# A change to a kernel

A Trainium2 kernel in raw Bass. Each change is traced through the code before it is run; then its result is given, and at the end why.

## The inputs

From the reference program:

~~~python
D_MODEL = 1024
BATCH = 1
SEQ = 128
DEPTH = 2
DEC_BATCH = 1
DEC_SEQ = 256
PAST_LEN = 128
GRID_W = 64
HEAD_DIM = 64
NA_HEADS = 4
NA_WIDTH = NA_HEADS * HEAD_DIM
NA_WIN_ROWS = 8
NA_WIN_COLS = 16
NA_QBLK_COLS = 16
NA_KBLK_COLS = NA_QBLK_COLS + NA_WIN_COLS
SC_WIDTH = 256
DA_HEADS = 4
DA_DIM = 64
DA_QK_WIDTH = 2 * DA_HEADS * DA_DIM
DA_V_WIDTH = DA_HEADS * 2 * DA_DIM
MIX_WIDTH = NA_WIDTH + SC_WIDTH + DA_V_WIDTH
IN_WIDTH = 3 * NA_WIDTH + 3 * SC_WIDTH + 2 * DA_QK_WIDTH + DA_V_WIDTH
IN_SPLITS = (NA_WIDTH, 2 * NA_WIDTH, 3 * NA_WIDTH,
             3 * NA_WIDTH + SC_WIDTH, 3 * NA_WIDTH + 2 * SC_WIDTH, 3 * NA_WIDTH + 3 * SC_WIDTH,
             3 * NA_WIDTH + 3 * SC_WIDTH + DA_QK_WIDTH, 3 * NA_WIDTH + 3 * SC_WIDTH + 2 * DA_QK_WIDTH)
QBLK = 128
ROPE_BASE = 10000.0
N_EXPERTS = 16
N_EXPERT_GROUPS = 4
EXPERTS_PER_GROUP = N_EXPERTS // N_EXPERT_GROUPS
TOP_K = 2
D_EXPERT = 256
DEEPNORM_ALPHA = (2 * DEPTH) ** 0.25
LN_EPS = 1e-5
def setup_inputs(seed: int = 0) -> dict:
    key = jax.random.key(seed)
    def nrm(i, shape, std):
        return jax.random.normal(jax.random.fold_in(key, i), shape, jnp.float32) * std
    D = D_MODEL
    return {
        "x_prompt": nrm(0, (BATCH, SEQ, D), 1.0),
        "x_sample": nrm(1, (DEC_BATCH, DEC_SEQ, D), 1.0),
        "cache_na_k": nrm(2, (DEC_BATCH, DEPTH, PAST_LEN, NA_HEADS, HEAD_DIM), 1.0),
        "cache_na_v": nrm(3, (DEC_BATCH, DEPTH, PAST_LEN, NA_HEADS, HEAD_DIM), 1.0),
        "cache_da_k": nrm(4, (DEC_BATCH, DEPTH, PAST_LEN, 2 * DA_HEADS, DA_DIM), 1.0),
        "cache_da_v": nrm(5, (DEC_BATCH, DEPTH, PAST_LEN, DA_HEADS, 2 * DA_DIM), 1.0),
        "c": nrm(6, (DEC_BATCH, D), 1.0),
        "c_ctx": nrm(7, (D,), 1.0),
        "w_mod": nrm(8, (DEPTH, D, 6 * D), 0.5 * D ** -0.5),
        "b_mod": nrm(9, (DEPTH, 6 * D), 0.02),
        "w_in": nrm(10, (DEPTH, D, IN_WIDTH), D ** -0.5),
        "na_rel_bias": nrm(11, (DEPTH, NA_HEADS, 2 * NA_WIN_ROWS - 1, 2 * NA_WIN_COLS - 1), 0.1),
        "sc_conv_w": nrm(12, (DEPTH, 3, SC_WIDTH), 3 ** -0.5),
        "sc_conv_b": nrm(13, (DEPTH, SC_WIDTH), 0.02),
        "da_lambda": nrm(14, (DEPTH, 4, DA_DIM), 0.1),
        "da_norm_g": 1.0 + nrm(15, (DEPTH, 2 * DA_DIM), 0.02),
        "w_out": nrm(16, (DEPTH, MIX_WIDTH, D), DEEPNORM_BETA * MIX_WIDTH ** -0.5),
        "ln1_g": 1.0 + nrm(17, (DEPTH, D), 0.02),
        "ln1_b": nrm(18, (DEPTH, D), 0.02),
        "w_router": nrm(19, (D, N_EXPERTS), D ** -0.5),
        "b_router": nrm(20, (N_EXPERTS,), 0.01),
        "moe_w1": nrm(21, (DEPTH, N_EXPERTS, D, D_EXPERT), D ** -0.5),
        "moe_w3": nrm(22, (DEPTH, N_EXPERTS, D, D_EXPERT), D ** -0.5),
        "moe_w2": nrm(23, (DEPTH, N_EXPERTS, D_EXPERT, D), DEEPNORM_BETA * D_EXPERT ** -0.5),
        "ln2_g": 1.0 + nrm(24, (DEPTH, D), 0.02),
        "ln2_b": nrm(25, (DEPTH, D), 0.02),
    }
def setup_inputs(seed=0):
    import zlib
    import numpy as np
    out = dict(_drawn_inputs(seed))
    spreads = {}
    factors = {'cache_na_k': 7.546,
     'cache_na_v': 6.631,
     'na_rel_bias': 64.0,
     'sc_conv_b': 30.94,
     'da_lambda': 4.216,
     'da_norm_g': 28.77,
     'b_router': 2.704}
    for name, (base, spread) in spreads.items():
        noise = np.random.default_rng([zlib.crc32(name.encode()), seed]).standard_normal(out[name].shape)
        drawn = base * np.exp(spread * noise) if base else spread * noise
        out[name] = __import__('jax').numpy.asarray(drawn.astype(out[name].dtype))
    for name, factor in factors.items():
        out[name] = (out[name] * factor).astype(out[name].dtype)
    return out
~~~

## The kernel

This version passes the check below. Parts that the changes do not touch are left out, as marked.

~~~python
from contextlib import ExitStack
import numpy as np
import concourse.bass as bass
from concourse import mybir
ALU = mybir.AluOpType
ACT = mybir.ActivationFunctionType
AX = mybir.AxisListType
F32 = mybir.dt.float32
BF16 = mybir.dt.bfloat16
U32 = mybir.dt.uint32
P = 128
D = 1024
KC = D // P
DEPTH = 2
TILES = 3
# ... lines 16 to 19 left out
NA_HEADS = 4
DH = 64
E = 16
GROUPS = 4
DE = 256
HALF = 64
PAIRS = E // 2
BLOCKS = (2 * T // HALF + E - 1 + T // HALF) // 2
EXPERT = 6144
UP = 4096
BUFS = 4
# ... lines 31 to 38 left out
T_FIRST, T_ACTIVE, T_COUNT, T_START, T_LAST, T_NONE, T_BLOCKS, T_WHO = 0, 1, 2, 3, 11, 12, 13, 21
STAGES = PAIRS + 1
# ... lines 41 to 47 left out
V_COL = {"dav": 0, "nav": 512}
# ... lines 49 to 52 left out
SLOT_BANK = {"A": 0, "B": 2, "C": 4, "D": 6, "E": 7}
STEPS = [("da", h, t) for h in range(DA_HEADS) for t in range(TILES)] + \
        [("na", h, t) for h in range(NA_HEADS) for t in range(TILES)]
# ... lines 56 to 63 stand in the diff
            jobs.append((("proj", proj), "BCA"[proj % 3]))
            proj += 1
            if piece in ("dak", "daq"):
                if proj >= 2:
# ... lines 68 to 74 stand in the diff
        if i + 2 < N_STEPS:
            jobs.append((("score", i + 2), "ABC"[(i + 2) % 3]))
# ... lines 77 to 91 left out
    turn, plan = {s: 0 for s in SLOT_BANK}, {}
    for name, slot in jobs:
        assert name not in plan, name
        plan[name] = (slot, turn[slot])
        turn[slot] += 1
    return plan, turn
def hybrid_step_kernel(nc, walls, experts_in, x_in, cond_in, cache_in, bias_in, conv_in, lam_in, lamc_in, gain_in,
                       ln_in, router_in, brouter_in, bmod_in, bmod1_in, const_in,
                       y_prompt, y_sample, new_na_k, new_na_v, new_da_k, new_da_v):
    plan, turns = psum_plan()
# ... lines 102 to 104 left out
    with ExitStack() as ctx:
        def sb(name, shape, dt=F32):
            return ctx.enter_context(nc.sbuf_tensor(name, shape, dt))
        def sem(name):
            return ctx.enter_context(nc.semaphore(name))
        big = sb("big", [P, RING * ITEM + 2 * TILES * D + 4608])
        ring = big[:, 0:RING * ITEM].rearrange("p (s n) -> p s n", s=RING)
        expert_w = big[:, 0:BUFS * EXPERT]
# ... lines 113 to 119 left out
        cache = sb("cache", [P, 1536])
        bias = attn[:, 0:1536].rearrange("p (h s c) -> p h s c", h=NA_HEADS, s=6)
# ... lines 122 to 125 left out
        ln_b = sb("ln_b", [P, 2, D])
        wide = sb("wide", [P, 1280])
        mrow = sb("mrow", [P, 4, 256])
        bmod1 = sb("bmod1", [P, DEPTH, 2, KC])
        modT = sb("modT", [P, 2, 2, KC])
# ... lines 131 to 133 left out
        lamv = sb("lamv", [P, 4, 64])
        lamc = sb("lamc", [P, 2])
        lams = sb("lams", [P, 8])
# ... lines 137 to 142 left out
        kout = cache[:, 0:768]
# ... lines 144 to 149 left out
        mxs = sb("mxs", [P, 3, 2])
# ... lines 151 to 159 stand in the diff
        sel = v_sb[:, :, :].rearrange("p a b -> p (a b)").bitcast(BF16)[:, 0:2 * TILES * P]\
# ... lines 161 to 167 left out
        tabu = sb("tabu", [P, 37], U32)
        gates = sb("gates", [P, 2, TILES])
# ... lines 170 to 176 left out
        xn = act_a
        h2 = shared[:, 0:3072].rearrange("p (t d) -> p t d", t=TILES)
        mix = tail[:, 0:TILES * D].rearrange("p (c t) -> p c t", c=8)
        hT = act_b.rearrange("p (k t) -> p k t", k=KC)
        kT = shared[:, 0:3072].rearrange("p (c t) -> p c t", c=6)
# ... lines 182 to 188 left out
        fetched = [shared[:, 1024 * i:1024 * i + 1024] for i in range(6)]
        arrived = [sem(f"arrived{s}") for s in range(RING)]
        ring_free = sem("ring_free")
        full = {s: sem(f"full_{s}") for s in SLOT_BANK}
# ... lines 193 to 209 stand in the diff
        max_ready, prob_ready, av_done = sem("max_ready"), sem("prob_ready"), sem("av_done")
        ms_ready, rms_ready, on_ready, mix_sc = sem("ms_ready"), sem("rms_ready"), sem("on_ready"), sem("mix_sc")
# ... lines 212 to 218 stand in the diff
        xT_full, xT_ready, up_full, up_exp, hid_ready, hidT_full, hidT_ready, down_full, yo_ready, yo_stored = (
            sem(n) for n in ("xT_full", "xT_ready", "up_full", "up_exp", "hid_ready", "hidT_full", "hidT_ready",
                             "down_full", "yo_ready", "yo_stored"))
        filled = sem("filled")
        silu_step = sem("silu_step")
        pick_in = [sem(f"pick_in{i}") for i in range(6)]
        x_out = sem("x_out")
        def bank(name, n=1):
            b = SLOT_BANK[plan[name][0]]
            return psum[:, b:b + n, :] if n > 1 else psum[:, b, :]
        def claim(eng, L, name):
            slot, turn = plan[name]
            eng.wait_ge(free[slot], L * turns[slot] + turn + 1)
        def produced(ins, name):
            ins.then_inc(full[plan[name][0]], 1)
        def await_product(eng, L, name):
            slot, turn = plan[name]
            eng.wait_ge(full[slot], L * turns[slot] + turn + 1)
        def read_out(ins, name):
            ins.then_inc(free[plan[name][0]], 1)
# ... lines 239 to 241 left out
        def before_last(L):
            return L.with_bounds(min_val=0, max_val=DEPTH - 2)
# ... lines 244 to 248 left out
            def link(ins):
                at[0] += 1
                ins.then_inc(done, 1)
                eng.wait_ge(done, at[0])
# ... lines 253 to 257 left out
        passed = {e: sem(f"passed_{e}") for e in ("sp", "pe", "act", "pool")}
        def stop_here(eng, name):
            eng.sem_inc(passed[name], 1)
        block = ctx.enter_context(nc.Block())
        @block.sync
        def _(sp):
            for s in range(RING):
                sp.dma_start(ring[:, s, :], walls[s]).then_inc(arrived[s], 16)
            with sp.Fori(0, DEPTH) as L:
# ... lines 267 to 278 left out
                with sp.If(L < DEPTH - 1):
                    fill(before_last(L), NEXT0 // RING)
                sp.wait_ge(table_ready, L + 1)
# ... lines 282 to 304 stand in the diff
                pe.wait_ge(arrived[j % RING], (L * (ITEMS // RING) + (j // RING + 2)) * 16)
                return ring[:, j % RING, :]
            def transposes(name, n, src):
                out = bank(name, 2).rearrange("p a b -> p (a b)") if n > 4 else bank(name)
                for k in range(n):
                    ins = pe.transpose(out[:, k * P:(k + 1) * P], src(k), ident)
                produced(ins, name)
# ... lines 312 to 415 left out
            def router_T(L, t):
                pe.wait_ge(h2_ready, 3 * L + t + 1)
                claim(pe, L, ("h2T", t))
                transposes(("h2T", t), KC, lambda k: h2[:, t, :].rearrange("p (a k) -> p a k", k=KC)[:, :, k])
# ... lines 420 to 433 left out
            def up(L, i, w):
                pe.wait_ge(xT_ready, i + L + 1)
                pe.wait_ge(hid_ready, i)
                for k in range(KC):
                    for h in range(2):
                        ins = pe.matmul(psD[HALF * h:HALF * h + HALF, :],
                                        xT[:, k * P + HALF * h:k * P + HALF * h + HALF],
                                        w[h][:, 2 * DE * k:2 * DE * k + 2 * DE],
                                        start=(k == 0), stop=(k == KC - 1), skip_group_check=True)
                ins.then_inc(up_full, 1)
# ... lines 444 to 459 left out
            def buffers(odd):
                return [expert_w[:, q * EXPERT:(q + 1) * EXPERT] for q in (2 * odd, 2 * odd + 1)]
            def stage(L, two, odd):
                w, last_w = buffers(odd), buffers(1 - odd)
                load = lambda at, low, high: pe.value_load(tabu[0:1, bass.ds(two * 2 + (at + odd), 1)], min_val=low, max_val=high)
# ... lines 465 to 488 stand in the diff
                pe.sem_inc(s, 1)
            pe.wait_ge(cond_ready, 2)
            first_mods(first_item)
            pe.wait_ge(const_in_s, 80)
# ... lines 493 to 503 stand in the diff
                    await_read(pe, L, ("hT", t))
                proj = 0
                for n, (piece, half_n) in enumerate(PIECES):
                    w = item(L, W_IN0 + n).rearrange("p (k n) -> p k n", k=KC)
                    jobs = TILES if piece in V_COL else 2
                    for j in range(jobs):
# ... lines 510 to 524 left out
                        if piece in ("dak", "daq"):
                            if proj >= 2:
# ... lines 527 to 532 stand in the diff
                transposes("kout", 6, lambda c: kT[:, c, 0:P])
# ... lines 534 to 552 left out
                with pe.If(L < DEPTH - 1):
# ... lines 554 to 569 stand in the diff
                place = bank("place")
# ... lines 571 to 587 left out
                first = pe.value_load(tabu[0:1, T_FIRST:T_FIRST + 1], min_val=1, max_val=BLOCKS * DEPTH + 1)
                tokens_T(L, first)
                with pe.Fori(0, PAIRS // 2) as two:
                    for odd in range(2):
                        stage(L, two, odd)
# ... lines 593 to 598 stand in the diff
        @block.scalar
# ... lines 600 to 607 stand in the diff
            for t in range(TILES):
                act.dma_start(x[:, t, :], x_in[t]).then_inc(x_in_s, 16)
# ... lines 610 to 615 left out
            act.activation(conds[:, 0, :, :], condv[:, :, :], ACT.Exp, scale=-1.0).then_inc(cond_exp, 1)
            for s in (xT_ready, up_exp, hidT_ready):
                act.sem_inc(s, 1)
# ... lines 619 to 635 stand in the diff
                        name = ("proj", proj)
                        await_product(act, L, name)
# ... lines 638 to 642 left out
                        else:
                            ins = act.activation(qT[:, QCH[piece] + 2 * half_n + j, :], bank(name)[:, 0:T], copy,
# ... lines 645 to 650 stand in the diff
                act.dma_start(new_da_k[L], kout[:, 0:512]).then_inc(state_out, 16)
                act.dma_start(new_na_k[L], kout[:, 512:768]).then_inc(state_out, 16)
                act.dma_start(new_da_v[L], v_sb[:, 0, 0:512]).then_inc(state_out, 16)
                act.dma_start(new_na_v[L], v_sb[:, 0, 512:768]).then_inc(state_out, 16)
# ... lines 655 to 708 left out
                def h2T_out(t):
                    name = ("h2T", t)
                    await_product(act, L, name)
                    read_out(act.activation(hT[:, :, t * P:(t + 1) * P],
                                            bank(name, 2).rearrange("p a (b q) -> p (a b) q", q=P), copy), name)
                    act.wait_ge(h2_ready, 3 * L + t + 1)
                    act.dma_start(h2_d[t * P:(t + 1) * P, :], h2[:, t, :]).then_inc(h2_stored, 16)
                def logit_exps(t):
                    name = ("logit", t)
                    await_product(act, L, name)
                    read_out(act.activation(rt[:, 0, t * E:(t + 1) * E], bank(name)[:, 0:E], ACT.Exp, scale=-1.0), name)
                def post_norm(t):
                    normalise(L, 3 + 2 * t, x[:, t, :], x[:, t, :])
                def pre_norm(t):
                    normalise(L, 4 + 2 * t, x[:, t, :], h2[:, t, :])
                post_norm(0)
# ... lines 725 to 737 stand in the diff
                first = act.value_load(tabu[0:1, T_FIRST:T_FIRST + 1], min_val=1, max_val=BLOCKS * DEPTH + 1)
# ... lines 739 to 761 left out
                with act.If(count > 1):
                    with act.Fori(1, count) as j:
                        up_exps(first + j)
                        tokens_out(first + j + 1)
# ... lines 766 to 773 stand in the diff
            act.wait_ge(x_out, 48)
            act.wait_ge(state_out, 64 * DEPTH + 16)
        @block.vector
        def _(dve):
            restart, link = chain(dve, dve_done)
            tt, ts, stt = dve.tensor_tensor, dve.tensor_scalar, dve.scalar_tensor_tensor
            def norm_stats(L, n, src):
                for half_n in range(2):
# ... lines 782 to 787 stand in the diff
                    dve.wait_ge(bmod_in_s, 64 * (L + 1))
                await_product(dve, L, name)
                link(tt(mrow[:, v - 2, :], bank(name)[:, 0:256], mrow[:, v - 2, :], ALU.add))
                dve.sem_inc(free[plan[name][0]], 1)
# ... lines 792 to 802 left out
            link(ts(conds[:, 1, :, :], conds[:, 0, :, :], 1.0, None, ALU.add))
# ... lines 804 to 809 stand in the diff
            dve.tensor_copy(constb[:, 2 * P:3 * P], wide[:, P:2 * P]).then_inc(constb_ready, 1)
# ... lines 811 to 815 left out
            def first_mods_out(layer, b):
# ... lines 817 to 823 left out
                dve.wait_ge(mod1_biased, layer + 1)
# ... lines 825 to 849 stand in the diff
                    src = (kT[:, c, :] if c < 4 else qT[:, c - 4, :])[:, P:P + LAT]
# ... lines 851 to 929 left out
                def gain_bias(t):
                    link(tt(x[:, t, :], x[:, t, :], ln_b[:, 0, :], ALU.mult))
                    link(tt(x[:, t, :], x[:, t, :], ln_b[:, 1, :], ALU.add))
                    dve.sem_inc(gained, 1)
                def first_residual(t):
                    name = ("y", t)
                    await_product(dve, L, name)
                    ins = tt(wide[:, 0:D], bank(name, 2).rearrange("p a b -> p (a b)"), gate_b[:, min(t, 1), :], ALU.mult)
                    read_out(ins, name)
                    await_read(dve, L, name)
# ... lines 940 to 950 stand in the diff
                first_residual(0)
                first_gain(0)
                dve.wait_ge(mod2_in, 16 * (L + 1))
# ... lines 954 to 966 stand in the diff
                def v44(n):
# ... lines 968 to 1046 left out
                t16 = lambda n: rt[:, n, :].rearrange("p (t e) -> p t e", t=TILES)
# ... lines 1048 to 1052 left out
                for a, who in ((0, 14), (1, 13)):
                    link(tt(v16(3), v16(0), v16(who), ALU.mult))
# ... lines 1055 to 1062 stand in the diff
                link(dve.tensor_reduce(st[:, 14:20], over, AX.X, ALU.add))
                link(stt(st[:, 8:14], st[:, 14:20], float(HALF), st[:, 8:14], ALU.mult, ALU.add))
# ... lines 1065 to 1077 left out
                for part in range(2):
                    for t in range(TILES):
                        ins = ts(where[:, t::TILES, part, :], blk[:, t::TILES, :],
# ... lines 1081 to 1086 stand in the diff
                read_out(tt(gidx[:, :], src[:, 0:COLS], pair[:, 0, 0:COLS], ALU.add), "index")
                first = dve.value_load(tabu[0:1, T_FIRST:T_FIRST + 1], min_val=1, max_val=BLOCKS * DEPTH + 1)
                count = dve.value_load(tabu[0:1, T_COUNT:T_COUNT + 1], min_val=1, max_val=BLOCKS)
                with dve.Fori(0, count) as j:
# ... lines 1091 to 1098 left out
                    dve.wait_ge(hidT_full, i)
# ... lines 1100 to 1154 stand in the diff
                with pool.If(L < 1):
                    pool.wait_ge(ln_in_s, 16)
# ... lines 1157 to 1180 left out
                first = pool.value_load(tabu[0:1, T_FIRST:T_FIRST + 1], min_val=1, max_val=BLOCKS * DEPTH + 1)
                count = pool.value_load(tabu[0:1, T_COUNT:T_COUNT + 1], min_val=1, max_val=BLOCKS)
                with pool.Fori(0, count + 1) as j:
# ... lines 1184 to 1186 left out
                    pool.wait_ge(gcol_ready, i + 1)
# ... lines 1188 to 1193 stand in the diff
                for t in range(TILES):
                    for a in range(2):
# ... lines 1196 to 1208 stand in the diff
    c[:, C_ID:C_ID + P] = np.eye(P)
# ... lines 1210 to 1236 left out
    up = np.concatenate([w1.reshape(DEPTH, E, P, KC, DE), w3.reshape(DEPTH, E, P, KC, DE)], axis=4)
# ... lines 1238 to 1270 left out
    cache = np.concatenate([a(cache_da_k)[0].reshape(DEPTH, P, 512), a(cache_na_k)[0].reshape(DEPTH, P, 256),
                            a(cache_da_v)[0].reshape(DEPTH, P, 512), a(cache_na_v)[0].reshape(DEPTH, P, 256)], axis=2)
    conv = np.concatenate([a(sc_conv_w), a(sc_conv_b)[:, None]], axis=1).reshape(DEPTH, 4, 2, P).transpose(0, 3, 2, 1)
    lam_init = [0.8 - 0.6 * math.exp(-0.3 * l) for l in range(DEPTH)]
    ins = {
        "weights": _weights(a(w_mod), a(w_in), a(w_out)),
        "experts": _experts(a(moe_w1), a(moe_w3), a(moe_w2)),
        "x": np.concatenate([a(x_prompt)[0], a(x_sample)[0]]).reshape(TILES, P, D),
        "cond": np.stack([a(c_ctx), a(c)[0]]).reshape(2, P, KC).transpose(1, 0, 2),
        "cache": cache,
# ... lines 1281 to 1292 left out
    ins = {k: np.ascontiguousarray(v) for k, v in ins.items()}
# ... lines 1294 to 1303 left out
~~~

## The check

Each version is built for the chip and then run in the instruction-level simulator with its race detector on. The run must end, and the outputs must be finite and agree with the reference within bounds. A version can fail by a data race, a semaphore race, a deadlock, NaN or inf, wrong values, a read of memory that it has not written, or a refusal by the build. The simulator fills memory that was never written with NaN and refuses most reads of bytes that still belong to an earlier tile. The race detector takes semaphore waits and drains, with what follows from them, as order. Queue order serves between TensorE's matmuls and transposes, except in the row-tile case below; on another engine it does not order a compute instruction's write after an earlier compute instruction's read, whatever the distance. It also counts as data races, when nothing orders them, two engines on one PSUM bank and 32-partition quadrant, reads included; two matmuls from different row tiles of one tiling mode into one bank and quadrant; and two Pool instructions in which different Q7 cores both read or both write the same 16 partitions, the cores being counted from each operand's start partition. A wait on an engine's compute instruction covers its earlier compute instructions. Most reads of SBUF or PSUM bytes last written under another tensor's name are refused, padding included.

## Change 1, to the kernel above

~~~diff
--- before.py
+++ after.py
@@ -56,8 +56,7 @@
 N_STEPS = len(STEPS)
 MIX_DELAY = 4
 def psum_plan():
-    jobs = [("cacheT", "A")]
-    jobs += [(("hT", t), "BCA"[t]) for t in range(TILES)]
+    jobs = [(("hT", t), "BCA"[t]) for t in range(TILES)]
     proj = 0
     for piece, half in PIECES:
         for j in range(TILES if piece in V_COL else 2):
@@ -68,7 +67,7 @@
                     jobs.append((("rope", proj - 2), "DE"[proj % 2]))
             elif proj == 9:
                 jobs.append((("rope", 7), "DE"[1]))
-    jobs.append(("kout", "B"))
+    jobs += [("cacheT", "C"), ("kout", "B")]
     jobs += [(("score", 0), "A"), (("score", 1), "B")]
     mixes = 0
     for i, (kind, h, t) in enumerate(STEPS):
@@ -151,9 +150,9 @@
         rsum = sb("rsum", [P, 3, 2])
         rinv = sb("rinv", [P, 3, 4])
         msr = sb("msr", [P, 4, TILES])
-        stats = sb("stats", [P, 3, 2, 6])
-        mv = sb("mv", [P, 3, 2])
-        lnv = sb("lnv", [P, 3, 4])
+        stats = sb("stats", [P, 6, 2, 6])
+        mv = sb("mv", [P, 6, 2])
+        lnv = sb("lnv", [P, 6, 3])
         half = sb("half", [P, 4])
         rt = sb("rt", [P, 16, TILES * E])
         pair = wide[:, 0:1024].rearrange("p (b n) -> p b n", b=2)
@@ -193,17 +192,19 @@
         free = {s: sem(f"free_{s}") for s in SLOT_BANK}
         dve_done, act_done, pool_done = sem("dve_done"), sem("act_done"), sem("pool_done")
         cond_in_s, const_in_s, x_in_s, layer_in_s = sem("cond_in"), sem("const_in"), sem("x_in"), sem("layer_in")
-        bmod_in_s = sem("bmod_in")
+        bmod_in_s, layer_bias_in = sem("bmod_in"), sem("layer_bias_in")
         ln_in_s = sem("ln_in")
         cond_exp, cond_ready = sem("cond_exp"), sem("cond_ready")
         constb_ready = sem("constb_ready")
         lam_dot, lam_exp = sem("lam_dot"), sem("lam_exp")
         stats_ready, rstd_ready, xn_ready = sem("stats_ready"), sem("rstd_ready"), sem("xn_ready")
+        pre_mv, pre_rstd, pre_xn = sem("pre_mv"), sem("pre_rstd"), sem("pre_xn")
         gained = sem("gained")
         mrow_ready, mod_stored = sem("mrow_ready"), sem("mod_stored")
         mod1_full, mod1_rows, mod1T_full, mod1_biased, mod1_ready = (
             sem(n) for n in ("mod1_full", "mod1_rows", "mod1T_full", "mod1_biased", "mod1_ready"))
         gate1_in, mod2_in, gate2_in = sem("gate1_in"), sem("mod2_in"), sem("gate2_in")
+        hT_second = sem("hT_second")
         roped = sem("roped")
         kout_ready, state_out = sem("kout_ready"), sem("state_out")
         bias_ready = sem("bias_ready")
@@ -212,7 +213,9 @@
         h2_ready, h2_stored = sem("h2_ready"), sem("h2_stored")
         mask_ready, sel_ready, sidx_ready = sem("mask_ready"), sem("sel_ready"), sem("sidx_ready")
         table_ready = sem("table_ready")
+        gates_ready, first_gated = sem("gates_ready"), sem("first_gated")
         pair_done = sem("pair_done")
+        up_used = sem("up_used")
         up_in = [sem(f"up_in{q}") for q in range(BUFS)]
         down_in = [sem(f"down_in{q}") for q in range(BUFS)]
         xg_in, gcol_ready = sem("xg_in"), sem("gcol_ready")
@@ -282,23 +285,30 @@
                 stop_here(sp, "sp")
                 active = sp.value_load(tabu[0:1, T_ACTIVE:T_ACTIVE + 1], min_val=1, max_val=E)
                 first = sp.value_load(tabu[0:1, T_FIRST:T_FIRST + 1], min_val=1, max_val=BLOCKS * DEPTH + 1)
-                for r in range(E):
-                    q = r % BUFS
-                    if r == 2:
-                        sp.wait_ge(xg_in, (first + L) * 16)
-                        stop_here(sp, "sp")
-                    if r >= BUFS:
-                        sp.wait_ge(pair_done, L * STAGES + ((r - BUFS) // 2 + 3))
-                        stop_here(sp, "sp")
-                    with sp.If(active > r - r % 2):
-                        who = sp.value_load(tabu[0:1, T_WHO + r:T_WHO + r + 1], min_val=0, max_val=E - 1)
-                        sp.dma_start(expert_w[:, q * EXPERT:q * EXPERT + UP], experts_in[L * E + who, :, 0:UP])\
-                            .then_inc(up_in[q], 16)
-                        sp.dma_start(expert_w[:, q * EXPERT + UP:(q + 1) * EXPERT], experts_in[L * E + who, :, UP:EXPERT])\
-                            .then_inc(down_in[q], 16)
+                for m in range(PAIRS):
+                    buffers = [(2 * m + h) % BUFS for h in range(2)]
+                    if m > 1:
+                        sp.wait_ge(up_used, L * PAIRS + (m - 1))
+                    stop_here(sp, "sp")
+                    with sp.If(active > 2 * m):
+                        who = [sp.value_load(tabu[0:1, T_WHO + 2 * m + h:T_WHO + 2 * m + h + 1], min_val=0, max_val=E - 1)
+                               for h in range(2)]
+                        for h, q in enumerate(buffers):
+                            sp.dma_start(expert_w[:, q * EXPERT:q * EXPERT + UP], experts_in[L * E + who[h], :, 0:UP])\
+                                .then_inc(up_in[q], 16)
+                        if m == 0:
+                            sp.wait_ge(xg_in, (first + L) * 16)
+                        if m > 1:
+                            sp.wait_ge(pair_done, L * STAGES + (m + 1))
+                        for h, q in enumerate(buffers):
+                            sp.dma_start(expert_w[:, q * EXPERT + UP:(q + 1) * EXPERT], experts_in[L * E + who[h], :, UP:EXPERT])\
+                                .then_inc(down_in[q], 16)
                     with sp.Else():
-                        sp.sem_inc(up_in[q], 16)
-                        sp.sem_inc(down_in[q], 16)
+                        if m > 1:
+                            sp.wait_ge(pair_done, L * STAGES + (m + 1))
+                        for q in buffers:
+                            sp.sem_inc(up_in[q], 16)
+                            sp.sem_inc(down_in[q], 16)
         @block.tensor
         def _(pe):
             def item(L, j):
@@ -465,24 +475,30 @@
                 start = load(T_START, 1, BLOCKS * DEPTH + 1)
                 blocks = load(T_BLOCKS, 0, T // HALF)
                 before = load(T_BLOCKS - 1, 0, T // HALF)
+                for h in range(2):
+                    pe.wait_ge(up_in[2 * odd + h], (L * (E // BUFS) + two + 1) * 16)
+                with pe.If(blocks > 0):
+                    up(L, start, w)
                 with pe.If(before > 0):
+                    for h in range(2):
+                        pe.wait_ge(down_in[2 * (1 - odd) + h], (L * (E // BUFS) + two + odd) * 16)
                     for n in range(2):
                         down(start, last_w, n)
                 pe.drain().then_inc(pair_done, 1)
-                for weights_in in (up_in, down_in):
-                    for h in range(2):
-                        pe.wait_ge(weights_in[2 * odd + h], (L * (E // BUFS) + two + 1) * 16)
                 with pe.If(blocks > 0):
-                    up(L, start, w)
                     tokens_T(L, start + 1)
                     hidden_T(start)
                     with pe.If(blocks > 1):
+                        for h in range(2):
+                            pe.wait_ge(down_in[2 * odd + h], (L * (E // BUFS) + two + 1) * 16)
+                        stop_here(pe, "pe")
                         with pe.Fori(1, blocks) as j:
                             up(L, start + j, w)
                             down(start + j, w, 0)
                             tokens_T(L, start + j + 1)
                             down(start + j, w, 1)
                             hidden_T(start + j)
+                pe.drain().then_inc(up_used, 1)
             for s in SLOT_BANK:
                 pe.sem_inc(free[s], 1)
             for s in (pair_done, xT_full, up_full, hidT_full, down_full):
@@ -493,11 +509,8 @@
             first_mods_T(0)
             pe.wait_ge(constb_ready, 4)
             with pe.Fori(0, DEPTH) as L:
-                pe.wait_ge(layer_in_s, (L + 1) * 16 * 6)
-                claim(pe, L, "cacheT")
-                transposes("cacheT", 6, lambda c: cache[:, c * P:(c + 1) * P])
                 for t in range(TILES):
-                    pe.wait_ge(xn_ready, 12 * L + t + 1)
+                    pe.wait_ge(pre_xn, 3 * L + t + 1)
                     claim(pe, L, ("hT", t))
                     transposes(("hT", t), KC, lambda k: xn[:, t, :].rearrange("p (a k) -> p a k", k=KC)[:, :, k])
                 for t in range(TILES):
@@ -527,6 +540,9 @@
                                 rope(L, proj - 2)
                         elif proj == 9:
                             rope(L, 7)
+                pe.wait_ge(layer_in_s, (L + 1) * 16 * 5)
+                claim(pe, L, "cacheT")
+                transposes("cacheT", 6, lambda c: cache[:, c * P:(c + 1) * P])
                 for n in (9, 10, 11):
                     await_read(pe, L, ("proj", n))
                 claim(pe, L, "kout")
@@ -554,16 +570,16 @@
                     claim(pe, L, ("logit", 0))
                     first_mods(lambda j: item(L, NEXT0 + j))
                 router_T(L, 0)
+                router_T(L, 1)
                 with pe.If(L < DEPTH - 1):
                     claim(pe, L, ("logit", 1))
                     first_mods_T(L + 1)
                 router(L, 0)
-                router_T(L, 1)
+                router_T(L, 2)
                 with pe.If(L < DEPTH - 1):
                     pe.wait_ge(mod1_ready, L + 2)
                     stop_here(pe, "pe")
                 router(L, 1)
-                router_T(L, 2)
                 router(L, 2)
                 pe.wait_ge(mask_ready, L + 1)
                 claim(pe, L, "place")
@@ -593,6 +609,8 @@
                 end = pe.value_load(tabu[0:1, T_LAST:T_LAST + 1], min_val=2, max_val=BLOCKS * DEPTH + 1)
                 before = pe.value_load(tabu[0:1, T_BLOCKS + PAIRS - 1:T_BLOCKS + PAIRS], min_val=0, max_val=T // HALF)
                 with pe.If(before > 0):
+                    for h in range(2):
+                        pe.wait_ge(down_in[2 + h], (L + 1) * (E // BUFS) * 16)
                     for n in range(2):
                         down(end, buffers(1), n)
                 pe.drain().then_inc(pair_done, 1)
@@ -600,8 +618,12 @@
         def _(act):
             restart, link = chain(act, act_done)
             copy = ACT.Copy
+            def pre_normalise(layer, t):
+                act.wait_ge(pre_rstd, 3 * layer + t + 1)
+                act.activation(xn[:, t, :], x[:, t, :], ACT.Identity, scale=lnv[:, 3 + t, 1:2],
+                               bias=lnv[:, 3 + t, 2:3]).then_inc(pre_xn, 1)
             def normalise(L, n, src, dst):
-                act.wait_ge(rstd_ready, 12 * L + n + 1)
+                act.wait_ge(rstd_ready, 9 * L + n - 2)
                 act.activation(dst, src, ACT.Identity, scale=lnv[:, n % 3, 1:2],
                                bias=lnv[:, n % 3, 2:3]).then_inc(xn_ready, 1)
             act.dma_start(condv[:, :, :], cond_in).then_inc(cond_in_s, 16)
@@ -619,17 +641,20 @@
             act.sem_inc(yo_ready, 2)
             act.sem_inc(yo_stored, 32)
             act.sem_inc(state_out, 16)
+            for t in range(TILES):
+                pre_normalise(0, t)
             with act.Fori(0, DEPTH) as L:
                 restart()
+                act.wait_ge(mod1_ready, L + 1)
                 for t in range(TILES):
-                    normalise(L, t, x[:, t, :], xn[:, t, :])
-                    if t == 0:
-                        await_product(act, L, "cacheT")
-                        read_out(act.activation(kT[:, :, 384:512],
-                                                bank("cacheT", 2).rearrange("p a b -> p (a b)")[:, 0:768]
-                                                .rearrange("p (c t) -> p c t", c=6), copy), "cacheT")
-                act.wait_ge(lam_dot, 2 * L + 2)
-                act.activation(lams[:, 2:4], lams[:, 0:2], ACT.Exp).then_inc(lam_exp, 1)
+                    name = ("hT", t)
+                    await_product(act, L, name)
+                    c = min(t, 1)
+                    for k in range(KC // 2, KC):
+                        ins = act.activation(hT[:, k, t * P:(t + 1) * P],
+                                             bank(name, 2).rearrange("p a b -> p (a b)")[:, k * P:(k + 1) * P],
+                                             ACT.Identity, scale=modT[:, c, 1, k:k + 1], bias=modT[:, c, 0, k:k + 1])
+                    ins.then_inc(hT_second, 1)
                 proj = 0
                 for piece, half_n in PIECES:
                     for j in range(TILES if piece in V_COL else 2):
@@ -645,6 +670,11 @@
                                                  scale=SCALE if piece in ("daq", "naq") else 1.0)
                         read_out(ins, name)
                         proj += 1
+                act.wait_ge(lam_dot, 2 * L + 2)
+                act.activation(lams[:, 2:4], lams[:, 0:2], ACT.Exp).then_inc(lam_exp, 1)
+                await_product(act, L, "cacheT")
+                read_out(act.activation(kT[:, :, 384:512], bank("cacheT", 2).rearrange("p a b -> p (a b)")[:, 0:768]
+                                        .rearrange("p (c t) -> p c t", c=6), copy), "cacheT")
                 await_product(act, L, "kout")
                 read_out(act.activation(kout[:, :], bank("kout", 2).rearrange("p a b -> p (a b)")[:, 0:768], copy), "kout")
                 await_read(act, L, "kout")
@@ -725,13 +755,13 @@
                 pre_norm(0)
                 post_norm(1)
                 pre_norm(1)
+                post_norm(2)
                 h2T_out(0)
-                post_norm(2)
-                logit_exps(0)
                 h2T_out(1)
                 pre_norm(2)
+                logit_exps(0)
+                h2T_out(2)
                 logit_exps(1)
-                h2T_out(2)
                 logit_exps(2)
                 act.wait_ge(table_ready, L + 1)
                 stop_here(act, "act")
@@ -766,8 +796,16 @@
                         block_out(first + j, j - 1)
                         hidden_out(first + j)
                 block_out(first + count, count - 1)
+                act.wait_ge(gates_ready, L + 1)
                 for t in range(TILES):
-                    normalise(L, 9 + t, x[:, t, :], x[:, t, :])
+                    act.wait_ge(pick_in[2 * t], 16 * (L + 1))
+                    act.activation(fetched[2 * t], fetched[2 * t], copy, scale=gates[:, 0, t:t + 1]).then_inc(first_gated, 1)
+                normalise(L, 9, x[:, 0, :], x[:, 0, :])
+                normalise(L, 10, x[:, 1, :], x[:, 1, :])
+                normalise(L, 11, x[:, 2, :], x[:, 2, :])
+                with act.If(L < DEPTH - 1):
+                    for t in range(TILES):
+                        pre_normalise(L + 1, t)
             for t in range(TILES):
                 act.wait_ge(gained, 6 * (DEPTH - 1) + 3 + t + 2)
                 act.dma_start(y_prompt if t == 0 else y_sample[(t - 1) * P:t * P, :], x[:, t, :]).then_inc(x_out, 16)
@@ -782,6 +820,11 @@
                     ins = dve.bn_stats(stats[:, n % 3, half_n, :], src[:, 512 * half_n:512 * half_n + 512])
                     link(ins)
                 dve.bn_aggr(mv[:, n % 3, :], stats[:, n % 3, :, :].rearrange("p a b -> p (a b)")).then_inc(stats_ready, 1)
+            def pre_stats(t):
+                for half_n in range(2):
+                    ins = dve.bn_stats(stats[:, 3 + t, half_n, :], x[:, t, 512 * half_n:512 * half_n + 512])
+                    link(ins)
+                dve.bn_aggr(mv[:, 3 + t, :], stats[:, 3 + t, :, :].rearrange("p a b -> p (a b)")).then_inc(pre_mv, 1)
             def mod_out(L, v):
                 name = ("mod", v)
                 if v == 2:
@@ -804,6 +847,9 @@
             link(dve.reciprocal(conds[:, 0, :, :], conds[:, 1, :, :]))
             tt(condT[:, :, 0:2], condv[:, :, :].rearrange("p c k -> p k c"),
                conds[:, 0, :, :].rearrange("p c k -> p k c"), ALU.mult).then_inc(cond_ready, 1)
+            dve.wait_ge(x_in_s, 48)
+            for t in range(TILES):
+                pre_stats(t)
             dve.wait_ge(const_in_s, 80)
             dve.tensor_copy(constb[:, 0:P], wide[:, 0:P]).then_inc(constb_ready, 1)
             dve.memset(constb[:, P:2 * P], 1.0).then_inc(constb_ready, 1)
@@ -825,25 +871,24 @@
                 ts(modT[:, :, 1, :], modT[:, :, 1, :], 1.0, None, ALU.add).then_inc(mod1_ready, 1)
             first_mods_rows(0)
             first_mods_out(0, bmod1[:, 0, :, :])
-            dve.wait_ge(x_in_s, 48)
             with dve.Fori(0, DEPTH) as L:
                 restart()
-                for t in range(TILES):
-                    dve.wait_ge(gained, 6 * L + 1) if t == 0 else None
-                    norm_stats(L, t, x[:, t, :])
-                dve.wait_ge(layer_in_s, (L + 1) * 16 * 6)
-                link(tt(wide[:, 0:128].rearrange("p (a b) -> p a b", a=2), lamv[:, 0:3:2, :], lamv[:, 1:4:2, :], ALU.mult))
-                for a in range(2):
-                    dve.tensor_reduce(lams[:, a:a + 1], wide[:, 64 * a:64 * a + 64], AX.X, ALU.add).then_inc(lam_dot, 1)
                 dve.wait_ge(mod1_ready, L + 1)
                 for t in range(TILES):
                     name = ("hT", t)
                     await_product(dve, L, name)
                     c = min(t, 1)
-                    for k in range(KC):
+                    for k in range(KC // 2):
                         ins = ts(hT[:, k, t * P:(t + 1) * P], bank(name, 2).rearrange("p a b -> p (a b)")[:, k * P:(k + 1) * P],
                                  modT[:, c, 1, k:k + 1], modT[:, c, 0, k:k + 1], ALU.mult, ALU.add)
-                    read_out(ins, name)
+                    link(ins)
+                    dve.wait_ge(hT_second, 3 * L + t + 1)
+                    dve.sem_inc(free[plan[name][0]], 1)
+                dve.wait_ge(layer_in_s, (L + 1) * 16 * 5)
+                link(tt(wide[:, 0:128].rearrange("p (a b) -> p a b", a=2), lamv[:, 0:3:2, :], lamv[:, 1:4:2, :], ALU.mult))
+                for a in range(2):
+                    dve.tensor_reduce(lams[:, a:a + 1], wide[:, 64 * a:64 * a + 64], AX.X, ALU.add).then_inc(lam_dot, 1)
+                dve.wait_ge(lam_dot, 2 * L + 2)
                 for c in range(8):
                     name = ("rope", c)
                     await_product(dve, L, name)
@@ -940,11 +985,11 @@
                     residual(t, wide[:, 0:D])
                     norm_stats(L, 3 + 2 * t, x[:, t, :])
                 def first_gain(t):
-                    dve.wait_ge(xn_ready, 12 * L + 4 + 2 * t)
+                    dve.wait_ge(xn_ready, 9 * L + 1 + 2 * t)
                     gain_bias(t)
                     norm_stats(L, 4 + 2 * t, x[:, t, :])
                 def modulate(t):
-                    dve.wait_ge(xn_ready, 12 * L + 5 + 2 * t)
+                    dve.wait_ge(xn_ready, 9 * L + 2 + 2 * t)
                     link(stt(h2[:, t, :], mod2_b[:, min(t, 1), 1, :], 1.0, h2[:, t, :], ALU.add, ALU.mult))
                     tt(h2[:, t, :], h2[:, t, :], mod2_b[:, min(t, 1), 0, :], ALU.add).then_inc(h2_ready, 1)
                 dve.wait_ge(ln_in_s, (2 * L + 1) * 16)
@@ -954,13 +999,12 @@
                 modulate(0)
                 first_residual(1)
                 first_gain(1)
+                first_residual(2)
+                modulate(1)
+                first_gain(2)
                 with dve.If(L < DEPTH - 1):
                     first_mods_rows(L + 1)
-                first_residual(2)
-                modulate(1)
-                with dve.If(L < DEPTH - 1):
                     first_mods_out(L + 1, bmod1[:, bass.ds(before_last(L) + 1, 1), :, :].rearrange("p u v k -> p (u v) k"))
-                first_gain(2)
                 modulate(2)
                 def v16(n):
                     return rt[:, n, :]
@@ -1055,8 +1099,6 @@
                     link(dve.tensor_reduce(st[:, 8 + 3 * a:11 + 3 * a], t16(3), AX.X, ALU.add))
                     link(tt(v16(3), v16(10), v16(who), ALU.mult))
                     link(dve.tensor_reduce(st[:, 14 + 3 * a:17 + 3 * a], t16(3), AX.X, ALU.add))
-                    link(tt(v16(3), v16(9), v16(who), ALU.mult))
-                    link(dve.tensor_reduce(gates[:, a, :], t16(3), AX.X, ALU.add))
                 over = pair[:, 0, 0:30].rearrange("p (c j) -> p c j", c=6)
                 link(tt(over, cols(st[:, 14:20], 5),
                         const[:, C_HALF + 1:C_HALF + 6].rearrange("p (u j) -> p u j", u=1).broadcast_to([P, 6, 5]), ALU.is_ge))
@@ -1081,6 +1123,10 @@
                                  const[:, C_TOK + 2 * t + part:C_TOK + 2 * t + part + 1], None, ALU.mult)
                 link(ins)
                 dve.sem_inc(sel_ready, 1)
+                for a, who in ((0, 14), (1, 13)):
+                    link(tt(v16(3), v16(9), v16(who), ALU.mult))
+                    link(dve.tensor_reduce(gates[:, a, :], t16(3), AX.X, ALU.add))
+                dve.sem_inc(gates_ready, 1)
                 await_product(dve, L, "index")
                 src = bank("index")[:, 0:2 * COLS]
                 link(dve.tensor_copy(pair[:, 0, 0:COLS], src[:, COLS:2 * COLS]))
@@ -1100,55 +1146,58 @@
                     tt(hid, silu, psD[:, DE:2 * DE], ALU.mult).then_inc(hid_ready, 1)
                 def combine(t):
                     a, b = fetched[2 * t], fetched[2 * t + 1]
-                    dve.wait_ge(pick_in[2 * t], 16 * (L + 1))
+                    dve.wait_ge(first_gated, 3 * L + t + 1)
                     dve.wait_ge(pick_in[2 * t + 1], 16 * (L + 1))
-                    link(ts(a, a, gates[:, 0, t:t + 1], None, ALU.mult))
                     link(stt(a, b, gates[:, 1, t:t + 1], a, ALU.mult, ALU.add))
                     link(tt(a, a, gate_b[:, min(t, 1), :], ALU.mult))
                     residual(t, a)
                     norm_stats(L, 9 + t, x[:, t, :])
-                def second_gain(t):
-                    dve.wait_ge(xn_ready, 12 * L + 10 + t)
-                    gain_bias(t)
                 dve.wait_ge(gate2_in, 16 * (L + 1))
                 dve.wait_ge(ln_in_s, (2 * L + 2) * 16)
                 combine(0)
                 combine(1)
-                second_gain(0)
                 combine(2)
-                second_gain(1)
-                second_gain(2)
+                dve.wait_ge(gained, 6 * L + 5)
+                pre_stats(0)
+                for t in (1, 2):
+                    dve.wait_ge(xn_ready, 9 * L + 7 + t)
+                    gain_bias(t)
+                    pre_stats(t)
         @block.gpsimd
         def _(pool):
             restart, link = chain(pool, pool_done)
             def rstd(L, n):
-                pool.wait_ge(stats_ready, 12 * L + n + 1)
-                b = n % 3
+                pool.wait_ge(stats_ready, 9 * L + n - 2)
+                reciprocal_root(n % 3, rstd_ready)
+            def pre_rstd_of(layer, t):
+                pool.wait_ge(pre_mv, 3 * layer + t + 1)
+                reciprocal_root(3 + t, pre_rstd)
+            def reciprocal_root(b, done):
                 link(pool.tensor_tensor(lnv[:, b, 0:1], mv[:, b, 1:2], half[:, 3:4], ALU.add))
                 link(pool.tensor_tensor(lnv[:, b, 1:2], lnv[:, b, 0:1], half[:, 0:1], ALU.pow))
                 pool.tensor_scalar(lnv[:, b, 2:3], mv[:, b, 0:1], lnv[:, b, 1:2], -1.0, ALU.mult, ALU.mult)\
-                    .then_inc(rstd_ready, 1)
+                    .then_inc(done, 1)
             def layer_loads(l):
                 pool.dma_start(cache[:, :], cache_in[l]).then_inc(layer_in_s, 16)
                 pool.dma_start(convp[:, :, :], conv_in[l]).then_inc(layer_in_s, 16)
                 pool.dma_start(lamv[:, :, :], lam_in[l].partition_broadcast(P)).then_inc(layer_in_s, 16)
                 pool.dma_start(lamc[:, :], lamc_in[l].partition_broadcast(P)).then_inc(layer_in_s, 16)
                 pool.dma_start(gain[:, :], gain_in[l].partition_broadcast(P)).then_inc(layer_in_s, 16)
-                pool.dma_start(bias[:, :, :, :], bias_in[l]).then_inc(layer_in_s, 16)
                 for g in range(4):
                     pool.dma_start(mrow[32 * g:32 * g + 32, :, :], bmod_in[l, g].partition_broadcast(32)).then_inc(bmod_in_s, 16)
             pool.wait_ge(cond_ready, 1)
+            for t in range(TILES):
+                pre_rstd_of(0, t)
+            layer_loads(0)
             pool.wait_ge(const_in_s, 80)
-            layer_loads(0)
+            pool.dma_start(bias[:, :, :, :], bias_in[0]).then_inc(layer_bias_in, 16)
             pool.sem_inc(gcol_ready, 1)
             with pool.Fori(0, DEPTH) as L:
                 restart()
                 pool.wait_ge(gained, 6 * L + 1)
                 stop_here(pool, "pool")
                 pool.dma_start(ln_b[:, :, :], ln_in[L, 0:2].partition_broadcast(P)).then_inc(ln_in_s, 16)
-                for t in range(TILES):
-                    rstd(L, t)
-                pool.wait_ge(layer_in_s, (L + 1) * 16 * 6)
+                pool.wait_ge(layer_bias_in, (L + 1) * 16)
                 flat = bias[:, :, :, :].rearrange("p h s c -> p (h s) c")
                 pool.tensor_tensor(flat, flat, const[:, C_MASK:C_MASK + GRID_W].rearrange("p (u c) -> p u c", u=1)
                                    .broadcast_to([P, 6 * NA_HEADS, GRID_W]), ALU.add).then_inc(bias_ready, 1)
@@ -1188,6 +1237,10 @@
                     stop_here(pool, "pool")
                     pool.indirect_dma_start(xg, None, h2_d[:, :],
                                             bass.IndirectOffsetOnAxis(gcol[:, 0:1], 0)).then_inc(xg_in, 16)
+                with pool.If(L < DEPTH - 1):
+                    pool.wait_ge(state_out, 64 * (L + 1) + 16)
+                    stop_here(pool, "pool")
+                    layer_loads(before_last(L) + 1)
                 pool.wait_ge(xT_ready, first + count + L + 1)
                 pool.wait_ge(yo_stored, (first + count) * 16 + 16)
                 stop_here(pool, "pool")
@@ -1196,13 +1249,19 @@
                         pool.indirect_dma_start(fetched[2 * t + a], None, moe_d[:, :],
                                                 bass.IndirectOffsetOnAxis(ridx[:, a, t:t + 1], 0))\
                             .then_inc(pick_in[2 * t + a], 16)
+                pool.wait_ge(ln_in_s, (2 * L + 2) * 16)
+                rstd(L, 9)
+                pool.wait_ge(xn_ready, 9 * L + 7)
+                link(pool.tensor_tensor(x[:, 0, :], x[:, 0, :], ln_b[:, 0, :], ALU.mult))
+                pool.tensor_tensor(x[:, 0, :], x[:, 0, :], ln_b[:, 1, :], ALU.add).then_inc(gained, 1)
+                rstd(L, 10)
+                rstd(L, 11)
+                for t in range(TILES):
+                    pre_rstd_of(L + 1, t)
                 with pool.If(L < DEPTH - 1):
-                    pool.wait_ge(state_out, 64 * (L + 1) + 16)
                     pool.wait_ge(pair_done, (L + 1) * STAGES + 1)
                     stop_here(pool, "pool")
-                    layer_loads(before_last(L) + 1)
-                for t in range(TILES):
-                    rstd(L, 9 + t)
+                    pool.dma_start(bias[:, :, :, :], bias_in[before_last(L) + 1]).then_inc(layer_bias_in, 16)
 def _constants():
     c = np.zeros((P, N_CONST), np.float32)
     p = np.arange(P)
~~~

### Trace

1. Inventory in diff order.
 - `psum_plan`: `cacheT` moves from slot A, first, to slot C, after the projections.
 - `stats`, `mv`, `lnv`: six rows each, `lnv` rows now 3 wide.
 - New semaphores: `layer_bias_in`, `pre_mv`, `pre_rstd`, `pre_xn`, `hT_second`, `gates_ready`, `first_gated`, `up_used`.
 - SP: expert loads by pair; up half behind `up_used`, down half behind `pair_done`.
 - PE stage: `up` before the previous pair's `down`, separate `down_in` waits, drain to `up_used`.
 - PE layer: `pre_xn`, late `cacheT`, `router_T` reordered.
 - ACT: `pre_normalise`, half of the hT evacuation, later lambda exp and `cacheT`, gate multiply on `fetched`.
 - DVE: `pre_stats`, half hT, `gates` computed later, mods moved after `first_gain(2)`.
 - Pool: earlier `layer_loads`, later bias load, gain of x tile 0.

2. Do ACT and DVE collide on the hT bank? `transposes` writes k at column 128k of two banks. DVE takes k=0..3, columns 0..511, the first bank. ACT takes k=4..7, columns 512..1023, the second. Their `hT` destinations are disjoint too. DVE links its last op, waits `hT_second` at `3*L+t+1`, and only then increments `free`, so PE's claim covers both readers. ACT reads `modT` after `mod1_ready >= L+1`, and DVE's next rewrite follows its `hT_second` waits. Closed.

3. Is `cacheT` numbered and covered in its new place? PE issues the projections, then `cacheT` on C (banks 4 and 5), then `kout` on B, which is the plan's order. Its first wait is `layer_in_s` at 80(L+1); the remaining loads per layer are cache, conv, lamv, lamc and gain, five times 16. ACT overwrites `cache[:, 0:768]` through `kout` only after the kout product, behind the cacheT transposes in PE order.
 The old waits on projections 9 to 11 covered ACT's cacheT copy; they no longer do. Score 0 is head 0, tile 0, the prompt, on slot A. Score 1, a sample tile, claims B after ACT's kout read, which follows the cacheT copy. Columns 384:512 are the cache keys, which the prompt tile should not need; the score lines are left out.

4. Pre-normalisation counts. DVE gives `pre_mv` 3 at startup and 3 per layer: 3, 6, 9. Pool waits 1..3, then 4..6 at L=0 and 7..9 at L=1. `pre_rstd` matches. ACT gives `pre_xn` 3 at startup and 3 at the end of L=0; PE waits 1..3, then 4..6. Initially Pool reads `half` after `cond_ready >= 1` and a DVE `pre_mv`; the writer of `half` is left out. Rows 3..5 of `lnv` are used up to index 2, which fits width 3.

5. Nine normalisations per layer. For n=3..11, `9*L+n-2` gives 1..9. ACT's order is 3, 4, 5, 6, 7, 8, then 9, 10, 11. `first_gain` waits 1, 3, 5 and `modulate` 2, 4, 6. Pool waits 7, DVE waits 8 and 9. DVE's `norm_stats` order is also 3..8. All agree.

6. Can the router reorder lock up? At L=0 PE runs first_mods, `router_T(0)`, `router_T(1)` (needs `h2_ready` 2), then first_mods_T. DVE reaches `modulate(1)` and `first_gain(2)` needing `xn_ready` 4 and 5. ACT gives both before `h2T_out(0)`. DVE then produces the rows, PE transposes, DVE finishes mods and `modulate(2)`, whose 6 comes from `pre_norm(2)`, after `h2T_out(1)`. PE's `router_T(2)` then proceeds and ACT reaches `h2T_out(2)` after `logit_exps(0)`. PE still waits `mod1_ready` before `router(L, 1)`. No cycle on the printed lines.

7. Expert buffers, L=0. Pair 2 reloads buffers 0 and 1: the up half waits `up_used >= 1`, stage 0 complete. Its down half waits `pair_done >= 3`: initial 1, stages 0 and 1, the latter having run pair 0's last down. Pair 7 waits `up_used` 6 and `pair_done` 8, stages 0..5 and 0..6. At L=1 the bases are 8 and 9.
 PE waits `up_in` at `(4L+two+1)*16`. For the previous pair's down, odd=1 gives two+1 fills of buffers 0,1 and odd=0 gives two fills of buffers 2,3. The last stage waits 64(L+1). With blocks above 1 the own down half is waited before the loop. An active pair with one block gets its down wait in the next stage, before `pair_done` licenses the refill, so no two fills mix in one count. The `xg_in` wait still precedes every load of buffers 2 and 3, and active is at least 1. Closed.

8. `up` before `down`: `up` waits `xT_ready` and `hid_ready`, neither of which needs that down. It uses psD; `hidden_T(start)` remains after the down that reads the older hidT. ACT's loop already takes up_exps, tokens_out, then block_out. Could ACT starve for tokens? PE issues down before tokens_T here, as before, without needing the later block_out of that same down.

9. `gates` moved past `sel_ready`. ACT waits `gates_ready >= L+1`, incremented after a linked reduce, then `pick_in[2*t]`, and scales `fetched[2*t]`. DVE waits `first_gated` at `3*L+t+1` and the other pick. Products read rows 9, 13, 14; the printed lines between do not write them, and a few lines there are left out.

10. `gained`: Pool's 6L+1 at entry implies an initial 1. First gains bring 6L+4, Pool's tile 0 gives 6L+5, DVE waits for it and gives 6L+6 and 6L+7. The final ACT waits 11, 12, 13 match. Pool touches x[0] after `xn_ready` 9L+7 and `ln_in_s`, with its two ops linked. DVE's `pre_stats(0)` follows the wait.

11. Are early `layer_loads` safe? They no longer wait for `pair_done`. They follow `state_out` and all gathers, whose `gcol_ready` rests on routing and so on attention; readers of cache values, lamv, gain and convp are finished. The bias, which aliases `attn`, still waits `pair_done`. Any other alias of `cache` would be in lines left out. `xn` is written early for L+1, but after rstd 11, hence after all picks and `yo_stored`. Pool drops its own `layer_in_s` wait; its printed reads need only the bias and its own wait. The Trainium skill warns that Pool instructions are not barriers between Q7 cores, yet the dependent Pool operations here are linked or semaphore-guarded.

12. The riskiest new access is sample score 1 reading cached keys in `kT`; its claim on slot B after `read_out(... "kout")` closes it. The other sensitive one, reloading an up half while down runs, is closed by `up_used` and disjoint column ranges. Residual risk sits in left-out aliases and score lines. The forecast is a pass.

Verdict before the run: it passes the check (chance of passing: 77 in 100).

### Result

The version passed the check.

## Why change 1 passed

A near version failed with a data race:

~~~text
RaceCondition: Single-core race (core 0)
READ(big) without proper synchronization with prior op WRITE(big) which is Activation instruction #22, but this READ is only synchronized with Activation instructions through #21.
Prior Instruction I-2674 : ACT Activation wait:S[full_A]>=R[Activation_tmp_2671] out=[dt.float32@big_set+21248:[[27136, 128], [1, 128]]] in=[dt.float32@psum_set+512:[[4096, 128], [1, 128]], dt.float32@modT_set+20:[[32, 128], [1, 1]], dt.float32@modT_set+28:[[32, 128], [1, 1]], 0] func=ActivationFunctionType.Identity 
[cut]
~~~

From that version to this one (the hunks that bear on the fault; 11 others are left out):

~~~diff
--- before.py
+++ after.py
@@ -882,7 +882,8 @@
                         ins = ts(hT[:, k, t * P:(t + 1) * P], bank(name, 2).rearrange("p a b -> p (a b)")[:, k * P:(k + 1) * P],
                                  modT[:, c, 1, k:k + 1], modT[:, c, 0, k:k + 1], ALU.mult, ALU.add)
+                    link(ins)
                     dve.wait_ge(hT_second, 3 * L + t + 1)
-                    read_out(ins, name)
-                dve.wait_ge(layer_in_s, (L + 1) * 16 * 6)
+                    dve.sem_inc(free[plan[name][0]], 1)
+                dve.wait_ge(layer_in_s, (L + 1) * 16 * 5)
                 link(tt(wide[:, 0:128].rearrange("p (a b) -> p a b", a=2), lamv[:, 0:3:2, :], lamv[:, 1:4:2, :], ALU.mult))
                 for a in range(2):
~~~

The delicate place is the split hT evacuation. DVE writes `range(KC // 2)` and ACT `range(KC // 2, KC)`, but PE learns of both through one count: `await_read(pe, L, ("hT", t))`, just before the projections. This version does `link(ins)`, then `dve.wait_ge(hT_second, 3 * L + t + 1)`, then `dve.sem_inc(free[plan[name][0]], 1)`, so the release follows both halves.

The near version had the same wait followed by `read_out(ins, name)`. That attaches the increment to `ins`, the `ts` already issued before the wait, so the wait did not hold it back. The PSUM page of the Trainium skill states that engine-attached updates fire on that instruction's completion, and that a sequencer-only increment does not wait for earlier engine work; hence `link(ins)` is needed too.

The message fits. I-2674 waits `full_A`, the slot of tile 2 ("BCA"[2]); it reads `psum_set+512`, which is k=4, with `modT_set+20` and `+28` for c=1. It is therefore ACT's first write of tile 2. The cover through #21 fits tile 1's `hT_second` wait, which precedes tile 2's `ts` ops. The reader is cut off; likely it is a PE projection matmul reading hT. The simulator pass does not settle the chip.

The trace in hindsight. Step 2 decided it: "waits `hT_second` at `3*L+t+1`, and only then increments `free`". It argued that this covers both PSUM readers; it did not say that the same count also guards PE's read of ACT's `hT` writes, which is what the near version's message shows. Step 12 ranked other accesses as riskiest and left this one out. Steps 3, 4, 9 and 11 leaned on left-out lines: what score 0 reads, who writes `half`, some lines beside the gates, and any other aliases of `cache`. The pass settles these for the simulator's run only.

To carry over. When an evacuation is split over two engines with one release count, check that the increment is issued after the wait on the other engine and not attached to an instruction issued before it, and check the consumers of the destination as well as the next claim of the bank.
